# A change to a kernel

A Trainium2 kernel in raw Bass. Each change is traced through the code before it is run; then its result is given, and at the end why.

## The inputs

From the reference program:

~~~python
D_MODEL = 1024
BATCH = 1
SEQ = 1024
DEPTH = 2
CHUNK = 64
N_EVEN = (DEPTH + 1) // 2
N_ODD = DEPTH // 2
A_HEADS = 8
A_KV_HEADS = 2
A_HEAD_DIM = 64
A_WINDOW = 128
A_WIN_CHUNKS = A_WINDOW // CHUNK
ROPE_THETA = 10000.0
B_HEADS = 4
B_HEAD_DIM = 128
B_CONV = 4
NORM_EPS = 1e-6
C_WIDTH = D_MODEL
C_HEADS = 4
C_BLOCK = C_WIDTH // C_HEADS
C_CONV = 4
C_EXP = 8.0
N_GROUPS = 4
EXPERTS_PER_GROUP = 8
N_EXPERTS = N_GROUPS * EXPERTS_PER_GROUP
TOP_K_INNER = 2
D_EXPERT = 512
MOE_BLOCK = 128
DN_ALPHA = (2.0 * DEPTH) ** 0.25
DN_BETA = (8.0 * DEPTH) ** -0.25
LN_EPS = 1e-5
A_Q = A_HEADS * A_HEAD_DIM
A_KV = A_KV_HEADS * A_HEAD_DIM
B_W = B_HEADS * B_HEAD_DIM
HYB_IN = A_Q + 2 * A_KV + 4 * B_W + 2 * B_HEADS
HYB_MIX = A_Q + B_W
HYB_SPLITS = [A_Q, A_Q + A_KV, A_Q + 2 * A_KV, A_Q + 2 * A_KV + 3 * B_W,
              A_Q + 2 * A_KV + 4 * B_W, A_Q + 2 * A_KV + 4 * B_W + B_HEADS]
kernel_name = "hybrid_swa_deltanet_rglru_hmoe"
F32 = jnp.float32
~~~

The reference program's inputs, by name, type and shape:

~~~text
x: float32 [1, 1024, 1024]
positions: int32 [1, 1024]
hyb_w_in: float32 [1, 1024, 2824]
hyb_sinks: float32 [1, 8]
hyb_conv_w: float32 [1, 4, 1536]
hyb_a_log: float32 [1, 4]
hyb_dt_bias: float32 [1, 4]
hyb_norm_g: float32 [1, 128]
hyb_w_out: float32 [1, 1024, 1024]
rec_w_in: float32 [1, 1024, 2048]
rec_conv_w: float32 [1, 4, 1024]
rec_conv_b: float32 [1, 1024]
rec_w_a: float32 [1, 4, 256, 256]
rec_b_a: float32 [1, 1024]
rec_w_x: float32 [1, 4, 256, 256]
rec_b_x: float32 [1, 1024]
rec_lambda: float32 [1, 1024]
rec_w_out: float32 [1, 1024, 1024]
moe_rg_w: float32 [2, 1024, 4]
moe_rg_b: float32 [2, 4]
moe_re_w: float32 [2, 1024, 32]
moe_re_b: float32 [2, 32]
moe_w_gate: float32 [2, 32, 1024, 512]
moe_w_up: float32 [2, 32, 1024, 512]
moe_w_down: float32 [2, 32, 512, 1024]
ln_g: float32 [2, 2, 1024]
ln_b: float32 [2, 2, 1024]
~~~

## The kernel

This version passes the check below. Parts that the changes do not touch are left out, as marked.

~~~python
from contextlib import ExitStack
import numpy as np
import concourse.bass as bass
from concourse import mybir
from concourse.alu_op_type import AluOpType as ALU
ACT = mybir.ActivationFunctionType
F32 = mybir.dt.float32
F32R = mybir.dt.float32r
I32 = mybir.dt.int32
AX = mybir.AxisListType.X
P = 128
SEQ = 1024
D = 1024
NT = SEQ // P
KC = D // P
HALF = 512
A_HEADS, A_KV, A_HD = 8, 2, 64
# ... lines 18 to 20 left out
NORM_EPS, LN_EPS = 1e-6, 1e-5
ALPHA = 4.0 ** 0.25
# ... lines 23 to 25 left out
F = 512
# ... lines 27 to 35 left out
C_ID, C_UTRI, C_USTRICT, C_ONES = 0, P, 2 * P, 3 * P
# ... lines 37 to 45 left out
N_ROW = R_ROUTE + 2 * ROUTES
# ... lines 47 to 55 left out
    half = A_HD // 2
# ... lines 57 to 69 left out
    def __init__(self, eng, sem, base=0):
        self.eng, self.sem, self.base, self.n = eng, sem, base, 0
    def link(self, ins):
        self.n += 1
        ins.then_inc(self.sem, 1)
        self.eng.wait_ge(self.sem, self.base + self.n)
# ... lines 76 to 78 left out
        def sb(name, shape, dt=F32, scope=ctx):
            return scope.enter_context(nc.sbuf_tensor(name, shape, dt))
        def sb_both(name, shape, scope=ctx):
# ... lines 82 to 85 left out
        def sem(name):
            stage_sems.append(nc.alloc_semaphore(name))
            return stage_sems[-1]
# ... lines 89 to 92 left out
        h_dram = nc.dram_tensor("h_rows", (SEQ, D), F32, kind="Internal").ap()
        y_dram = nc.dram_tensor("expert_rows", (2 * SEQ, D), F32, kind="Internal").ap()
        ps = ctx.enter_context(nc.psum_tensor("ps", [P, 8, HALF], F32))
        h, h_r = sb_both("h", [P, NT, D])
        hT, hT_r = sb_both("hT", [P, KC, SEQ])
        cst = sb("cst", [P, N_CONST])
        rows = sb("rows", [P, N_ROW])
        gates = sb("gates", [P, 2, NT])
# ... lines 101 to 106 left out
        for layer in range(2):
# ... lines 108 to 125 left out
        self.nc, self.a, self.sb, self.sem = nc, a, sb, sem
        self.sb_both, self.h_r, self.hT_r = sb_both, h_r, hT_r
        self.ps, self.h, self.hT, self.cst, self.rows = ps, h, hT, cst, rows
        self.gates, self.src_idx, self.dst_idx, self.ctl = gates, src_idx, dst_idx, ctl
        self.h_dram, self.y_dram = h_dram, y_dram
    def c(self, at, n=P):
        return self.cst[:, at:at + n]
# ... lines 133 to 144 left out
    nc, a, sb, sem = m.nc, m.a, m.sb, m.sem
# ... lines 146 to 148 left out
    scope = ExitStack()
# ... lines 150 to 170 left out
def project(m, qT, kT, v_tok, z, bkq, vb, vb_r, beta, g_raw):
    nc, a, sb, sem, ps, hT = m.nc, m.a, m.sb, m.sem, m.ps, m.hT
    scope = ExitStack()
    with scope:
# ... lines 175 to 189 left out
        eps = sb("eps", [P, 1], scope=scope)
# ... lines 191 to 197 left out
        proj, evac, post, fin = sem("projected"), sem("evacuated"), sem("posted"), sem("finished")
        conv, silu = sem("convolved"), sem("activated")
        s_dve, s_act, rooted = sem("proj_dve"), sem("proj_act"), sem("proj_rooted")
        x_taken, x_split, w_taken, w_split = (sem(x) for x in ("x_taken", "x_split", "w_taken", "w_split"))
        ang, trig, soft_in, soft_out, zero = sem("angle"), sem("trig"), sem("soft_in"), sem("soft_out"), sem("padded")
        PI = float(np.float32(3.1415925))
        with nc.Block() as block:
            @block.sync
            def _(sp):
                sp.dma_start(w_vs[:], a["w_vs"]).then_inc(s_wv, 16)
                for q in range(4):
                    cols = slice(2 * q * P, 2 * (q + 1) * P)
                    sp.dma_start(hT[:, :, cols], a["xT"][:, :, cols]).then_inc(s_x[q], 16)
                sp.dma_start(m.cst[:], a["cst"]).then_inc(s_in, 16)
                sp.dma_start(m.rows[:], a["rows"].partition_broadcast(P)).then_inc(s_in, 16)
                sp.dma_start(pos, a["positions"].partition_broadcast(P)).then_inc(s_in, 16)
                sp.dma_start(conv_w[:], a["conv_w"]).then_inc(s_in, 16)
                sp.dma_start(w_z[:], a["w_z"]).then_inc(s_wz, 16)
                for n in range(N_CH):
                    if n >= 2:
                        sp.wait_ge(proj, 2 * NT + n - 1)
                    sp.dma_start(w_ch[:, n % 2], a["w_ch"][n]).then_inc(s_w[n % 2], 16)
            @block.tensor
            def _(pe):
# ... lines 222 to 235 left out
                def main(n):
                    pe.wait_ge(w_split, n + 1)
                    pe.wait_ge(evac, 2 * NT if n < 2 else 2 * NT + n - 1)
                    for c in range(KC):
                        if n == 0:
                            pe.wait_ge(x_split, c + 1)
                        for u in range(2):
                            cols = slice(u * HALF, (u + 1) * HALF)
# ... lines 244 to 273 left out
            def _(act):
# ... lines 275 to 307 left out
                def root(n):
                    act.wait_ge(post, n + 1)
                    act.wait_ge(fin, n)
                    act.activation(tmp.rearrange("p (u f) -> p u f", u=2), ps[:, 4 + 2 * (n % 2):6 + 2 * (n % 2), :],
                                   ACT.Sqrt, bias=eps[:, 0:1]).then_inc(rooted, 1)
# ... lines 313 to 333 left out
            def _(v):
# ... lines 335 to 346 left out
                for k, dst in enumerate((sin, cos)):
# ... lines 348 to 355 left out
                    last = v.tensor_scalar(dst, dst, PI, -PI, ALU.min, ALU.max)
# ... lines 357 to 402 left out
                for n in range(N_CH):
                    if n >= N_QK:
# ... lines 405 to 409 left out
                        for k in range(1, CONV):
                            ins = v.scalar_tensor_tensor(acc, raw[:, n % 2, k:k + SEQ], conv_w[:, i, k:k + 1], acc,
# ... lines 412 to 420 left out
def attention(m, qT, kT, v_tok, z, inverse):
    nc, sb, sem, ps, hT = m.nc, m.sb, m.sem, m.ps, m.hT
    scope = ExitStack()
    C = P // 2
    with scope:
# ... lines 426 to 429 left out
        scored, masked, maxed, expsink, expd, normed = (sem(f"att_{x}") for x in
            ("scored", "masked", "maxed", "expsink", "exp", "normed"))
        turned, p_out, mixed, y_done = (sem(f"att_{x}") for x in ("p_turned", "p_out", "pv_done", "y_done"))
        s_dve, s_v, before = sem("att_dve"), sem("att_v_back"), sem("att_v_zero")
        raw = lambda t: ps[:, 2 * (t % 2):2 * (t % 2) + 2, :].rearrange("p b (h w) -> p (b h) w", w=P)
        with nc.Block() as block:
            @block.sync
            def _(sp):
                sp.dma_start(v_back[C:, :, :], v_tok[0:C, :, :]).then_inc(s_v, 16)
                sp.dma_start(v_back[0:C, 1:, :], v_tok[C:, 0:NT - 1, :]).then_inc(s_v, 16)
                inverse.load(sp)
                inverse.store(sp)
            @block.gpsimd
            def _(pool):
                pool.memset(v_back[0:C, 0, :], 0.0).then_inc(before, 1)
                norm_g = m.rows[:, None, R_NORM:R_NORM + P].to_broadcast([P, B_HEADS, P])
                for t in range(NT):
                    zt = z[:, t, :].rearrange("p (h w) -> p h w", w=P)
                    pool.tensor_tensor(zt, zt, norm_g, ALU.mult)
# ... lines 449 to 497 left out
            def _(v):
# ... lines 499 to 512 left out
                def normalise(t):
                    mt = mx[:, t % 3]
                    v.wait_ge(expd, t + 1)
                    steps.link(v.tensor_tensor(mt[:, 2, :], mt[:, 2, :], mt[:, 1, :], ALU.add))
                    steps.link(v.reciprocal(mt[:, 3, :], mt[:, 2, :]))
                    v.tensor_tensor(s[:, t % 3], s[:, t % 3], mt[:, 3, :, None].to_broadcast([P, A_HEADS, P]), ALU.mult
                                    ).then_inc(normed, 1)
# ... lines 520 to 526 left out
            def _(act):
                def exps(t):
# ... lines 529 to 533 left out
                    for hd in range(A_HEADS):
                        src = raw(t)[:, hd] if t else s[:, 0, hd]
                        ins = act.activation(s[:, t % 3, hd], src, ACT.Exp, scale=A_HD ** -0.5,
                                             bias=mt[:, 0, hd:hd + 1], accum_out=mt[:, 2, hd:hd + 1])
# ... lines 538 to 556 left out
SUB = 32
def delta_keys(m, bkq, kbg, kg, attnT, beta, g_raw, Gc, glast, at_dram, bt_dram, s_sys):
    nc, sb, sem, ps = m.nc, m.sb, m.sem, m.ps
    scope = ExitStack()
    H = B_HEADS
    with scope:
# ... lines 563 to 568 left out
        summed, gc_out, bg_exp, bg_out, b_turned, bt_out = (sem(f"dk_{x}") for x in
# ... lines 570 to 575 left out
        span = lambda t: slice(t * P, (t + 1) * P)
        with nc.Block() as block:
# ... lines 578 to 634 left out
            def _(pool):
                for t in range(NT):
                    j = t % 2
                    pool.wait_ge(expd, t + 1)
                    pool.tensor_tensor(decay[:, j], decay[:, j], m.cst[:, None, C_UTRI:C_UTRI + P].to_broadcast([P, H, P]),
                                       ALU.mult).then_inc(masked, 1)
                    pool.wait_ge(gexp, t + 1)
                    pool.wait_ge(kk, t + 1)
                    pool.tensor_tensor(bkq[:, 1, :, span(t)], bkq[:, 1, :, span(t)], expg[:, j], ALU.mult).then_inc(qg_out, 1)
            @block.vector
            def _(v):
# ... lines 646 to 655 left out
                for t in range(NT):
# ... lines 657 to 667 left out
                    v.tensor_tensor(bkq[:, 0, :, span(t)], both[:, :, 0, :], decay[:, j], ALU.mult).then_inc(at_out, 1)
                    v.tensor_tensor(attnT[:, :, span(t)], both[:, :, 1, :], decay[:, j], ALU.mult).then_inc(attn_out, 1)
            @block.sync
            def _(sp):
                sp.wait_ge(bt_out, 1)
                sp.dma_start(bt_dram, bT[:]).then_inc(s_sys, 16)
                for t in range(NT):
                    sp.wait_ge(at_out, t + 1)
                    for b in range(P // SUB):
                        rows = slice(SUB * b, SUB * (b + 1))
                        cols = slice(t * P + SUB * b, t * P + SUB * (b + 1))
                        sp.dma_start(at_dram[t, :, b].rearrange("h j i -> j h i"), bkq[rows, 0, :, cols]).then_inc(s_sys, 16)
class Inverse:
    def __init__(self, m, scope, at_dram, bt_dram, t_dram, s_sys, s_inv):
        sb, sem = m.sb, m.sem
# ... lines 683 to 687 left out
        self.written, self.stored = s_sys, s_inv
        self.loaded, self.ready = sem("iv_in"), sem("iv_ready")
# ... lines 690 to 693 left out
    def store(self, sp):
        for k, x in enumerate((self.T, self.A)):
            sp.wait_ge(self.ready, k + 1)
            sp.dma_start(self.t_dram[k].rearrange("t h b i c -> (t h b) i c"), x[:]).then_inc(self.stored, 16)
# ... lines 698 to 704 left out
    def eliminate(self, v, steps, j):
        rows, cols = SUB - 1 - j, j + 1
# ... lines 707 to 710 left out
        ins = v.tensor_tensor(below, below, part, ALU.subtract)
        if j < SUB - 2:
            steps.link(ins)
        else:
            ins.then_inc(self.ready, 1)
    def turn(self, v):
        v.wait_ge(self.ready, 1)
        v.tensor_copy(self.A[:], self.T[:].rearrange("p i c -> p c i")).then_inc(self.ready, 1)
# ... lines 719 to 725 left out
def delta_net(m, z, bkq, vb, kbg, kg, attnT, beta, glast, t_dram, s_inv):
    nc, sb, sem, ps, hT = m.nc, m.sb, m.sem, m.ps, m.hT
    scope = ExitStack()
    H = B_HEADS
    PAIRS = NT // 2
    with scope:
# ... lines 732 to 738 left out
        eps = sb("dn_eps", [P, 1], scope=scope)
# ... lines 740 to 742 left out
        span = lambda t: slice(t * P, (t + 1) * P)
# ... lines 744 to 751 left out
        squared, rms_out, s_dve = sem("dn_squared"), sem("dn_rms"), sem("dn_dve")
# ... lines 753 to 755 left out
        with nc.Block() as block:
            @block.gpsimd
            def _(pool):
                for x in (T, TT):
                    pool.memset(x[:], 0.0).then_inc(zero, 1)
            @block.sync
            def _(sp):
                sp.wait_ge(s_inv, 32)
                sp.wait_ge(zero, 4)
                for t in range(NT):
                    j = t % 2
                    if t >= 2:
                        sp.wait_ge(t5_out, t - 1)
                    for b in range(P // SUB):
                        at = slice(SUB * b, SUB * (b + 1))
                        for k, x in enumerate((T, TT)):
                            sp.dma_start(x[at, j, :, at], t_dram[k, t, :, b].rearrange("h i c -> i h c")).then_inc(s_t[j], 16)
                    for b in range(0, P // SUB, 2):
                        rows = slice(SUB * b, SUB * (b + 1))
                        to = slice(SUB * (b + 1), SUB * (b + 2))
                        sp.dma_start(C5[rows, j, :, to], bkq[rows, 0, :, t * P + SUB * (b + 1):t * P + SUB * (b + 2)]
                                     ).then_inc(s_t[j], 16)
                    if t >= 2:
                        sp.wait_ge(x6_mm, t - 1)
                    sp.dma_start(C6[0:P // 2, j, :, P // 2:], bkq[0:P // 2, 0, :, t * P + P // 2:(t + 1) * P]).then_inc(s_c6[j], 16)
# ... lines 781 to 866 left out
            def _(v):
                steps = Steps(v, s_dve)
                for x in (C5, C6):
                    v.memset(x[:], 0.0).then_inc(zero, 1)
                v.memset(eps[:], NORM_EPS).then_inc(zeroed, 1)
                v.memset(state[:, 0], 0.0).then_inc(s_out, 1)
                def scale(t, mm, bank_of, dst, done):
                    v.wait_ge(mm, t + 1)
                    v.tensor_tensor(dst[:, t % 2], bank(bank_of(t)), col(beta[:, t]), ALU.mult).then_inc(done, 1)
# ... lines 876 to 888 left out
                def next_state(t):
# ... lines 890 to 893 left out
                    for hd in range(H):
                        ins = v.scalar_tensor_tensor(state[:, 1 - j, hd], state[:, j, hd], glast[:, t, hd:hd + 1],
                                                     head(KV, hd), ALU.mult, ALU.add)
                    ins.then_inc(s_out, 1)
                def finish(t):
# ... lines 899 to 902 left out
                    steps.link(v.reciprocal(ms[:, j], ms[:, j]))
                    steps.link(v.tensor_tensor(o[:, j], bank(OB(t)), col(ms[:, j]), ALU.mult))
                    v.tensor_tensor(o[:, j], o[:, j], z[:, t, :].rearrange("p (h w) -> p h w", w=P), ALU.mult).then_inc(y_out, 1)
                for p in range(PAIRS + 1):
                    join, use = stages(p)
                    for t in join:
                        scale(t, x5_mm, XB, X5, x5_out)
# ... lines 910 to 915 left out
                    for t in join:
                        scale(t, x6_mm, XB, X6, x6_out)
# ... lines 918 to 926 left out
            def _(act):
                act.wait_ge(zeroed, 1)
                def copy_uw(t):
# ... lines 930 to 933 left out
                    act.activation(wT[:, j], bank(XB(t)), ACT.Copy)
                    act.activation(u[:, j], bank(TB(t)), ACT.Copy).then_inc(uw_out, 1)
                def rms(t):
# ... lines 937 to 944 left out
                    act.activation(ms[:, j], ms[:, j], ACT.Sqrt, scale=1.0 / P, bias=eps[:, 0:1]).then_inc(rms_out, 1)
                def copy_y(t):
                    act.wait_ge(y_turned, t + 1)
                    act.activation(hT[:, 4:8, span(t)], bank(YB), ACT.Copy).then_inc(y_done, 1)
# ... lines 949 to 955 left out
                        copy_y(t)
def recurrent(m, gate):
    nc, a, sb, sem, ps, hT = m.nc, m.a, m.sb, m.sem, m.ps, m.hT
    scope = ExitStack()
    with scope:
        w_ch, w_lo = m.sb_both("rw_ch", [P, 2, KC, P], scope=scope)
        w_hi = sb("rw_hi", [P, 2, KC, P], F32R, scope=scope)
        x_hi = sb("rx_hi", [P, KC, SEQ], F32R, scope=scope)
        x_lo = m.hT_r
        r, i, root, den = (m.h[:, 2 * k:2 * k + 2, :] for k in range(4))
        w_ax = sb("w_ax", [P, 2, 4, 2, 2 * P], scope=scope)
# ... lines 967 to 972 stand in the diff
        s_dve, ax_mm, ax_out, decays, scanned = sem("r_dve"), sem("ax_mm"), sem("ax_out"), sem("r_decays"), sem("scanned")
# ... lines 974 to 983 stand in the diff
            @block.sync
# ... lines 985 to 990 stand in the diff
                    if n == 3:
                        sp.dma_start(w_ax[:], a["w_ax"]).then_inc(s_ax, 16)
            @block.tensor
            def _(pe):
                def project_chunk(n):
                    j = n % 2
                    pe.wait_ge(w_split, n + 1)
                    if n >= 2:
                        pe.wait_ge(evac, n - 1)
                    for c in range(KC):
                        if n == 0:
                            pe.wait_ge(x_split, c + 1)
                        for hf in range(2):
                            cols = slice(hf * HALF, (hf + 1) * HALF)
                            mm = three(pe, ps[:, 2 * j + hf, :], (w_hi[:, j, c, :], w_lo[:, j, c, :]),
                                       (x_hi[:, c, cols], x_lo[:, c, cols]), c == 0, c == KC - 1)
                    mm.then_inc(proj, 1)
                def gates_of(c):
                    hd, q = c // 2, c % 2
                    pe.wait_ge(conv, 2 * hd + 2)
                    for x in range(2):
                        if c:
                            pe.wait_ge(ax_out, 2 * c + x - 1)
                        for hf in range(2):
                            for kt in range(2):
                                mm = pe.matmul(ps[:, 4 + 2 * x + hf, :], w_ax[:, x, hd, kt, q * P:(q + 1) * P],
                                               xr[:, 2 * hd + kt, hf * HALF:(hf + 1) * HALF], start=(kt == 0), stop=(kt == 1))
# ... lines 1018 to 1025 left out
            def _(act):
                def take_w(n):
                    act.wait_ge(s_w[n % 2], 16 * (n // 2 + 1))
                    act.activation(w_hi[:, n % 2], w_ch[:, n % 2], ACT.Copy).then_inc(w_taken, 1)
                take_w(0)
                for c in range(KC):
                    act.activation(x_hi[:, c, :], hT[:, c, :], ACT.Copy).then_inc(x_taken, 1)
                take_w(1)
                act.wait_ge(lam_in, 1)
                act.activation(rate[:, 1, :], rate[:, 1, :], ACT.Exp, scale=-1.0).then_inc(lam_exp, 1)
                act.wait_ge(zero, 1)
                for n in range(KC):
                    act.wait_ge(proj, n + 1)
                    if n >= 2:
                        act.wait_ge(conv, n - 1)
                    act.activation(raw[:, n % 2, CONV - 1:].rearrange("p (u f) -> p u f", u=2),
                                   ps[:, 2 * (n % 2):2 * (n % 2) + 2, :], ACT.Copy).then_inc(evac, 1)
                    take_w(n + 2)
                act.wait_ge(rate_out, 1)
                for c in range(KC):
                    n, j = KC + c, c % 2
                    for x, dst in enumerate((r, i)):
                        act.wait_ge(ax_mm, 2 * c + x + 1)
                        if c >= 2:
                            act.wait_ge(scanned, c - 1)
                        act.activation(dst[:, j, :].rearrange("p (u f) -> p u f", u=2), ps[:, 4 + 2 * x:6 + 2 * x, :],
                                       ACT.Sigmoid, bias=vec[:, 5 + x, c:c + 1]).then_inc(ax_out, 1)
                    act.wait_ge(ax_out, 2 * c + 2)
                    act.activation(root[:, j, :], r[:, j, :], ACT.Tanh, scale=rate[:, 0, c:c + 1]).then_inc(tanhed, 1)
                    act.activation(r[:, j, :], r[:, j, :], ACT.Exp, scale=rate[:, 5, c:c + 1]).then_inc(decays, 1)
                    act.wait_ge(prepared, c + 1)
                    act.activation(root[:, j, :], root[:, j, :], ACT.Sqrt).then_inc(rooted, 1)
                    act.wait_ge(proj, n + 1)
                    if c == 5:
# ... lines 1060 to 1065 left out
            def _(v):
                steps = Steps(v, s_dve)
# ... lines 1068 to 1072 left out
                for c in range(KC):
                    v.wait_ge(x_taken, c + 1)
                    take_low(v, x_lo[:, c, :], hT[:, c, :], x_hi[:, c, :]).then_inc(x_split, 1)
# ... lines 1076 to 1085 left out
                for n in range(KC):
# ... lines 1087 to 1090 left out
                    for k in range(1, CONV):
                        ins = v.scalar_tensor_tensor(dst, raw[:, n % 2, k:k + SEQ], vec[:, k, n:n + 1], dst,
                                                     ALU.mult, ALU.add)
                        if k < CONV - 1:
                            steps.link(ins)
                    ins.then_inc(conv, 1)
# ... lines 1097 to 1101 left out
                for c in range(KC):
                    j = c % 2
                    s, hc = root[:, j, :], den[:, j, :]
# ... lines 1105 to 1112 left out
                    v.wait_ge(rooted, c + 1)
# ... lines 1114 to 1124 left out
class LayerNorm:
    def __init__(self, m, name, scope, g_row, b_row):
        self.h, self.g_row, self.b_row = m.h, g_row, b_row
        self.stats = m.sb(f"{name}_stats", [P, 2, 17], scope=scope)
        self.eps = m.sb(f"{name}_eps", [P, 1], scope=scope)
        self.varied, self.rooted, self.scaled, self.normed, self.gained, self.ready = (
            m.sem(f"{name}_{x}") for x in ("varied", "rooted", "scaled", "normed", "gained", "ready"))
    def statistics(self, v, steps, t):
        x, st = self.h[:, t, :], self.stats[:, t % 2]
        v.bn_stats(st[:, 0:6], x[:, 0:HALF])
        steps.link(v.bn_stats(st[:, 6:12], x[:, HALF:]))
        v.bn_aggr(st[:, 12:14], st[:, 0:12]).then_inc(self.varied, 1)
    def root(self, act, t):
        st = self.stats[:, t % 2]
        act.wait_ge(self.varied, t + 1)
        act.activation(st[:, 14:15], st[:, 13:14], ACT.Sqrt, bias=self.eps[:, 0:1]).then_inc(self.rooted, 1)
    def scale(self, v, steps, t):
        st = self.stats[:, t % 2]
        v.wait_ge(self.rooted, t + 1)
        steps.link(v.reciprocal(st[:, 15:16], st[:, 14:15]))
        v.scalar_tensor_tensor(st[:, 16:17], st[:, 12:13], -1.0, st[:, 15:16], ALU.mult, ALU.mult).then_inc(self.scaled, 1)
    def normalise(self, act, t):
        x, st = self.h[:, t, :], self.stats[:, t % 2]
        act.wait_ge(self.scaled, t + 1)
        act.activation(x, x, ACT.Identity, scale=st[:, 15:16], bias=st[:, 16:17]).then_inc(self.normed, 1)
    def gain(self, v, t):
        v.wait_ge(self.normed, t + 1)
        v.tensor_tensor(self.h[:, t, :], self.h[:, t, :], self.g_row, ALU.mult).then_inc(self.gained, 1)
    def shift(self, pool, t):
        pool.wait_ge(self.gained, t + 1)
        pool.tensor_tensor(self.h[:, t, :], self.h[:, t, :], self.b_row, ALU.add).then_inc(self.ready, 1)
def out_projection(m, layer, raw, landed, y):
    nc, a, sb, sem, ps, h, hT = m.nc, m.a, m.sb, m.sem, m.ps, m.h, m.hT
    scope = ExitStack()
    n_ = lambda x: f"{x}_o{layer}"
    with scope:
        w_out, w_lo = m.sb_both(n_("w_out"), [P, KC, D], scope=scope)
        w_hi = sb(n_("w_out_hi"), [P, KC, D], F32R, scope=scope)
        y_in, y_hi, y_lo = y
        if y_hi is None:
            y_hi = sb(n_("y_hi"), [P, KC, SEQ], F32R, scope=scope)
        ln = sb(n_("ln"), [P, 2, D], scope=scope)
        norm = LayerNorm(m, n_("norm"), scope, ln[:, 0, :], ln[:, 1, :])
        ready = norm.ready
# ... lines 1169 to 1171 left out
        s_ln, proj, summed, turned, out, stored, s_dve = (sem(n_(x)) for x in
# ... lines 1173 to 1176 left out
        with nc.Block() as block:
            @block.gpsimd
            def _(pool):
                pool.wait_ge(s_ln, 16)
                for t in range(NT):
                    norm.shift(pool, t)
            @block.sync
            def _(sp):
                for q in range(4):
                    sp.dma_start(w_out[:, 2 * q:2 * q + 2, :], a["w_out"][layer][:, 2 * q:2 * q + 2, :]).then_inc(s_w[q], 16)
                sp.dma_start(ln[:], a["ln"][layer, 0].partition_broadcast(P)).then_inc(s_ln, 16)
                sp.dma_start(w_route[:], a["w_route"][layer]).then_inc(s_wr, 16)
                residual = a["x"] if layer == 0 else m.h_dram
                sp.dma_start(h[:], residual.rearrange("(t p) d -> p t d", p=P)).then_inc(s_h, 16)
                for k in range(EARLY):
                    load_piece(sp, m, layer, 0, k, raw[:, k, :], landed[k])
                for t in range(NT):
                    sp.wait_ge(ready, t + 1)
                    sp.dma_start(m.h_dram[t * P:(t + 1) * P, :], h[:, t, :]).then_inc(stored, 16)
                sp.wait_ge(stored, 16 * NT)
            @block.tensor
            def _(pe):
                def turn(t):
                    pe.wait_ge(ready, t + 1)
                    if t >= 1:
                        pe.wait_ge(out, t)
                    for c in range(KC):
                        mm = pe.transpose(ps[:, 4 + c // 4, (c % 4) * P:(c % 4 + 1) * P], h[:, t, c::KC], m.c(C_ID))
                    mm.then_inc(turned, 1)
# ... lines 1206 to 1210 left out
                for t in range(NT):
                    rows = slice(t * P, (t + 1) * P)
                    pe.wait_ge(y_split, t + 1)
                    if t >= 2:
                        pe.wait_ge(summed, t - 1)
                    for c in range(KC):
                        if t == 0:
                            pe.wait_ge(w_split, c + 1)
                        for hf in range(2):
                            cols = slice(hf * HALF, (hf + 1) * HALF)
                            mm = three(pe, ps[:, 2 * (t % 2) + hf, :], (y_hi[:, c, rows], y_lo[:, c, rows]),
                                       (w_hi[:, c, cols], w_lo[:, c, cols]), c == 0, c == KC - 1)
                    mm.then_inc(proj, 1)
# ... lines 1224 to 1233 left out
            def _(v):
                steps = Steps(v, s_dve)
                steps.link(v.memset(norm.eps[:], LN_EPS))
                for kind, n in order:
                    if kind == "y":
                        v.wait_ge(y_taken, n + 1)
                        rows = slice(n * P, (n + 1) * P)
                        take_low(v, y_lo[:, :, rows], y_in[:, :, rows], y_hi[:, :, rows]).then_inc(y_split, 1)
# ... lines 1242 to 1244 left out
                v.wait_ge(s_ln, 16)
                v.wait_ge(s_h, 16)
                for t in range(NT):
                    v.wait_ge(proj, t + 1)
                    x = h[:, t, :].rearrange("p (u f) -> p u f", u=2)
                    v.scalar_tensor_tensor(x, x, ALPHA, ps[:, 2 * (t % 2):2 * (t % 2) + 2, :], ALU.mult, ALU.add
                                           ).then_inc(summed, 1)
                    v.wait_ge(summed, t + 1)
# ... lines 1253 to 1256 left out
            def _(act):
                for kind, n in order:
                    if kind == "y":
                        rows = slice(n * P, (n + 1) * P)
                        act.activation(y_hi[:, :, rows], y_in[:, :, rows], ACT.Copy).then_inc(y_taken, 1)
                    else:
                        act.wait_ge(s_w[n // 2], 16)
                        act.activation(w_hi[:, n, :], w_out[:, n, :], ACT.Copy).then_inc(w_taken, 1)
                for t in range(NT + 1):
                    if t < NT:
                        norm.root(act, t)
                        norm.normalise(act, t)
                    if t:
                        act.wait_ge(turned, t)
                        act.activation(hT[:, :, (t - 1) * P:t * P],
                                       ps[:, 4:6, :].rearrange("p b (c w) -> p (b c) w", w=P), ACT.Copy).then_inc(out, 1)
# ... lines 1273 to 1276 left out
        src, steps = w.rearrange("e (p c) f -> p (e c) f", c=KC), KC // 2
    else:
        src, steps = w.rearrange("e (c p) f -> p (e c) f", c=FC), FC // 2
    at = (k % 2) * steps
    sp.dma_start(dst.rearrange("p (c f) -> p c f", c=steps), src[:, at:at + steps, :]).then_inc(landed, 16)
def router(m, layer):
    nc, a, sb, sem, ps, hT, cst = m.nc, m.a, m.sb, m.sem, m.ps, m.hT, m.cst
    scope = ExitStack()
    n_ = lambda x: f"{x}_r{layer}"
    with scope:
# ... lines 1287 to 1301 left out
        s_exp, exp_out, onehots, prefixed, s_dve, assigned, tabled = (sem(n_(x)) for x in
            ("exp_in", "exp_out", "onehots", "prefixed", "dve", "assigned", "tabled"))
        with nc.Block() as block:
            @block.tensor
            def _(pe):
                pe.wait_ge(onehots, 1)
                flat = both[:].rearrange("p t e -> p (t e)")
                pe.matmul(ps[:, 1, 0:NT * EXPERTS], m.c(C_USTRICT), flat, start=True, stop=True)
                pe.matmul(ps[:, 2, 0:NT * EXPERTS], m.c(C_ONES), flat, start=True, stop=True).then_inc(prefixed, 1)
                pe.wait_ge(assigned, 1)
                for x in range(2):
                    for t in range(NT):
                        mm = pe.matmul(ps[:, 3, 0:TABLE], slot[:, x, t, :], blk[:, x, t, :],
                                       start=(x + t == 0), stop=(x == 1 and t == NT - 1))
                mm.then_inc(tabled, 1)
            @block.scalar
            def _(act):
                act.wait_ge(s_exp, 1)
                act.activation(g4[:, 1], g4[:, 1], ACT.Exp).then_inc(exp_out, 1)
                act.wait_ge(s_exp, 2)
                act.activation(k[:, 5, :], k[:, 5, :], ACT.Exp).then_inc(exp_out, 1)
            @block.vector
            def _(v):
# ... lines 1325 to 1411 left out
                val, none, row = tab[:, 0, :], tab[:, 1, :], tab[:, 2, :]
# ... lines 1413 to 1419 left out
def expert_blocks(m, layer, raw, landed):
    nc, a, sb, sem, ps, cst, hT = m.nc, m.a, m.sb, m.sem, m.ps, m.cst, m.hT
    scope = ExitStack()
    n_ = lambda x: f"{x}_e{layer}"
    with scope:
# ... lines 1425 to 1464 left out
        with nc.Block() as block:
# ... lines 1466 to 1527 left out
            def _(pe):
# ... lines 1529 to 1533 left out
                def into_hidden(j, p, bank, c0):
                    pe.wait_ge(split, p.number() + 1)
                    for c in range(c0, c0 + 4):
                        cols = slice((c - c0) * F, (c - c0 + 1) * F)
# ... lines 1538 to 1540 left out
                def out_of_hidden(p, c0):
                    pe.wait_ge(split, p.number() + 1)
                    for c in range(c0, c0 + 2):
                        for half in range(2):
                            at = (c - c0) * D + half * HALF
                            cols = slice(at, at + HALF)
                            mm = three(pe, ps[:, 6 + half, :], (hid_hi[:, c, :], hid_lo[:, c, :]),
                                       (w_hi[:, p.split, cols], w_lo[:, p.split, cols]), c == 0, c == FC - 1)
                    mm.then_inc(used, 1)
                def turn_hidden(b):
                    pe.wait_ge(hid_out, b + 1)
                    for c in range(FC):
                        mm = pe.transpose(ps[:, 4, c * P:(c + 1) * P], hid[:, c * P:(c + 1) * P], m.c(C_ID))
# ... lines 1554 to 1580 left out
            def _(act):
                def take(p):
# ... lines 1583 to 1585 left out
                    act.activation(w_hi[:, p.split, :], ring[p.raw], ACT.Copy).then_inc(taken, 1)
                def take_x(b, j):
                    act.wait_ge(x_turned, b + 1)
                    act.activation(x_hi[:, j].rearrange("p c w -> p (c w)"), ps[:, 0:2, :].rearrange("p b f -> p (b f)"),
                                   ACT.Copy).then_inc(x_high, 1)
                def take_hidden(b):
                    act.wait_ge(h_turned, b + 1)
                    act.activation(hid_hi[:].rearrange("p c w -> p (c w)"), ps[:, 4, :], ACT.Copy).then_inc(h_high, 1)
                def copy_y(b, j, done):
                    act.wait_ge(used, done)
                    act.wait_ge(y_free, b + 1)
                    act.activation(y[:, j, :], ps[:, 6:8, :].rearrange("p b f -> p (b f)"), ACT.Copy).then_inc(y_out, 1)
# ... lines 1598 to 1644 left out
                    if not first(q, j):
                        rest(Piece(q, j, 4))
                        rest_hidden(b - 1)
                        rest(Piece(q, j, 5))
                    rest_x(b + 1, 1 - j)
                rest_x(0, 0)
                r = every_block(v, body)
                multiply(2 * r + 1, 12 * r + 8)
                rest(Piece(r, 2, 0))
                rest_hidden(2 * r + 1)
                rest(Piece(r, 2, 1))
def combine(m, layer, out):
# ... lines 1657 to 1730 stand in the diff
            moe_w_down, ln_g, ln_b):
    def by_row(w):
        return w.reshape(P, KC, w.shape[-1])
    def tiles(w):
        return by_row(w).reshape(P, KC, -1, P).transpose(2, 0, 1, 3)
    w = hyb_w_in[0]
    q = w[:, 0:512].reshape(D, 2, 4, A_HD).transpose(0, 2, 1, 3).reshape(D, 512)
    ch = np.concatenate([q, w[:, 512:640], w[:, 768:2304]], axis=1)
    cols = lambda v: v.reshape(KC, P).T
    rec = rec_w_in[0]
    out = {
        "x": x[0],
# ... lines 1743 to 1745 left out
        "rows": np.concatenate([hyb_sinks[0], hyb_a_log[0], hyb_dt_bias[0], hyb_norm_g[0],
                                moe_rg_b[0], moe_re_b[0], moe_rg_b[1], moe_re_b[1]]),
        "w_ch": tiles(ch),
        "w_vs": by_row(np.concatenate([w[:, 640:768], w[:, 2816:2824]], axis=1)),
        "w_z": by_row(w[:, 2304:2816]),
        "conv_w": hyb_conv_w[0].T.reshape(12, P, CONV).transpose(1, 0, 2),
        "w_out": np.stack([hyb_w_out[0], rec_w_out[0]]).reshape(2, KC, P, D).transpose(0, 2, 1, 3),
        "rec_w_ch": tiles(np.concatenate([rec[:, D:], rec[:, :D]], axis=1)),
        "rec_vec": np.stack([cols(v) for v in (*rec_conv_w[0], rec_conv_b[0], rec_b_a[0], rec_b_x[0], rec_lambda[0])], axis=1),
        "w_ax": np.stack([rec_w_a[0], rec_w_x[0]]).reshape(2, 4, 2, P, 2 * P).transpose(3, 0, 1, 2, 4),
        "w_route": np.concatenate([moe_rg_w, moe_re_w], axis=2).reshape(2, P, KC, ROUTES),
        "moe_w_gate": moe_w_gate,
# ... lines 1758 to 1763 stand in the diff
    from concourse import bacc
    from concourse.bass_utils import run_bass_kernel_spmd
    arrays = lay_out(**{k: np.asarray(v) for k, v in inputs.items()})
    nc = bacc.Bacc("TRN2", target_bir_lowering=False, num_devices=1)
    a = {k: nc.dram_tensor(f"in_{k}", v.shape, mybir.dt.from_np(v.dtype), kind="ExternalInput").ap() for k, v in arrays.items()}
    out = nc.dram_tensor("out", (1, SEQ, D), F32, kind="ExternalOutput").ap()
    program(nc, a, out)
    r = run_bass_kernel_spmd(nc, [{f"in_{k}": v for k, v in arrays.items()}], core_ids=[0])
    return r.results[0]["out"]
~~~

## The check

Each version is built for the chip and then run in the instruction-level simulator with its race detector on. The run must end, and the outputs must be finite and agree with the reference within bounds. A version can fail by a data race, a semaphore race, a deadlock, NaN or inf, wrong values, a read of memory that it has not written, or a refusal by the build. The simulator fills memory that was never written with NaN and refuses most reads of bytes that still belong to an earlier tile. The race detector takes semaphore waits and drains, with what follows from them, as order. Queue order serves between TensorE's matmuls and transposes, except in the row-tile case below; on another engine it does not order a compute instruction's write after an earlier compute instruction's read, whatever the distance. It also counts as data races, when nothing orders them, two engines on one PSUM bank and 32-partition quadrant, reads included; two matmuls from different row tiles of one tiling mode into one bank and quadrant; and two Pool instructions in which different Q7 cores both read or both write the same 16 partitions, the cores being counted from each operand's start partition. A wait on an engine's compute instruction covers its earlier compute instructions. Most reads of SBUF or PSUM bytes last written under another tensor's name are refused, padding included.

## Change 1, to the kernel above

~~~diff
--- before.py
+++ after.py
@@ -967,6 +967,8 @@
         vec = sb("rec_vec", [P, 8, KC], scope=scope)
         rate = sb("rate", [P, 6, KC], scope=scope)
         xr = sb("xr", [P, KC, SEQ], scope=scope)
+        row = sb("row", [P, 2, D], scope=scope)
+        ln = sb("rec_ln", [P, 2, D], scope=scope)
         raw = gate[:, 5:KC, :].rearrange("p c s -> p (c s)")[:, 0:2 * (CONV - 1 + SEQ)].rearrange("p (j s) -> p j s", j=2)
         s_vec, s_ax, s_w = sem("vec_in"), sem("ax_in"), [sem(f"rw_in{j}") for j in range(2)]
         proj, evac, conv, zero = sem("r_proj"), sem("r_evac"), sem("r_conv"), sem("r_zero")
@@ -974,10 +976,31 @@
         x_taken, x_split, w_taken, w_split = (sem(x) for x in ("rx_taken", "rx_split", "rw_taken", "rw_split"))
         lam_in, lam_exp, rate_out, rooted, prepared = (sem(x) for x in ("lam_in", "lam_exp", "rate_out", "rooted", "prepared"))
         driven, gated, tanhed = sem("r_driven"), sem("r_gated"), sem("r_tanhed")
+        s_ln, s_row = sem("rec_ln_in"), [sem(f"row_in{j}") for j in range(2)]
+        row_out, gained, shifted = [sem(f"row_out{j}") for j in range(2)], sem("row_gained"), sem("row_shifted")
         N = 2 * KC
         with nc.Block() as block:
             @block.gpsimd
             def _(pool):
+                def load_row(t):
+                    pool.dma_start(row[:, t % 2, :], m.h_dram[t * P:(t + 1) * P, :]).then_inc(s_row[t % 2], 16)
+                pool.wait_ge(proj, 1)
+                for t in range(2):
+                    load_row(t)
+                pool.wait_ge(s_ln, 16)
+                for t in range(NT):
+                    x = row[:, t % 2, :]
+                    pool.wait_ge(s_row[t % 2], 16 * (t // 2 + 1))
+                    pool.tensor_tensor(x, x, ln[:, 0, :], ALU.mult).then_inc(gained, 1)
+                    pool.wait_ge(gained, t + 1)
+                    pool.tensor_tensor(x, x, ln[:, 1, :], ALU.add).then_inc(shifted, 1)
+                    pool.wait_ge(shifted, t + 1)
+                    pool.dma_start(m.h_dram[t * P:(t + 1) * P, :], x).then_inc(row_out[t % 2], 16)
+                    if 0 < t < NT - 1:
+                        pool.wait_ge(row_out[(t - 1) % 2], 16 * ((t - 1) // 2 + 1))
+                        load_row(t + 1)
+                for j in range(2):
+                    pool.wait_ge(row_out[j], 16 * (NT // 2))
                 for c in range(KC):
                     pool.wait_ge(ax_out, 2 * c + 2)
                     pool.tensor_tensor(i[:, c % 2, :], i[:, c % 2, :], xr[:, c, :], ALU.mult).then_inc(driven, 1)
@@ -985,6 +1008,8 @@
             def _(sp):
                 sp.dma_start(vec[:], a["rec_vec"]).then_inc(s_vec, 16)
                 for n in range(N):
+                    if n == 2:
+                        sp.dma_start(ln[:], a["ln"][0, 1].partition_broadcast(P)).then_inc(s_ln, 16)
                     if n >= 2:
                         sp.wait_ge(proj, n - 1)
                     sp.dma_start(w_ch[:, n % 2], a["rec_w_ch"][n]).then_inc(s_w[n % 2], 16)
@@ -1657,74 +1682,152 @@
     nc, a, sb, sem, ps, h, hT = m.nc, m.a, m.sb, m.sem, m.ps, m.h, m.hT
     scope = ExitStack()
     n_ = lambda x: f"{x}_c{layer}"
+    last = out is not None
     with scope:
-        ln = sb(n_("ln"), [P, 2, D], scope=scope)
-        y = sb(n_("y"), [P, 4, 2, D], scope=scope)
-        norm = LayerNorm(m, n_("norm"), scope, ln[:, 0, :], ln[:, 1, :])
-        ready = norm.ready
-        s_y = [sem(n_(f"y_in{q}")) for q in range(4)]
-        s_ln, weighted, summed, turned, copied, stored, s_dve = (sem(n_(x)) for x in
-            ("ln_in", "weighted", "summed", "turned", "ht_out", "stored", "dve"))
-        dest = m.h_dram if out is None else out[0]
+        y = sb(n_("y"), [P, NT, 2, D], scope=scope)
+        diag = sb(n_("diag"), [P, NT, 2, P], scope=scope)
+        ln = sb(n_("ln"), [P, 2, D], scope=scope) if last else None
+        ln_col = None if last else sb(n_("ln_col"), [P, 2, KC], scope=scope)
+        stats = sb(n_("stats"), [P, 2, 17], scope=scope)
+        eps = sb(n_("eps"), [P, 1], scope=scope)
+        s_y = [[sem(n_(f"y{k}_in{t}")) for k in range(2)] for t in range(NT)]
+        s_ln, spread, mixed, summed, varied, rooted, scaled, normed = (sem(n_(x)) for x in
+            ("ln_in", "spread", "mixed", "summed", "varied", "rooted", "scaled", "normed"))
+        gained, ready, turned, copied, high_out, stored, s_dve = (sem(n_(x)) for x in
+            ("gained", "ready", "turned", "ht_out", "high_out", "stored", "dve"))
+        LAST = NT - 1
+        span = lambda t: slice(t * P, (t + 1) * P)
+        half = lambda hf: slice(hf * HALF, (hf + 1) * HALF)
         with nc.Block() as block:
-            @block.gpsimd
-            def _(pool):
-                pool.wait_ge(s_ln, 16)
-                for t in range(NT):
-                    norm.gain(pool, t)
-                    norm.shift(pool, t)
+            if last:
+                @block.gpsimd
+                def _(pool):
+                    pool.wait_ge(s_ln, 16)
+                    for t in range(LAST):
+                        pool.wait_ge(gained, t + 1)
+                        pool.tensor_tensor(h[:, t, :], h[:, t, :], ln[:, 1, :], ALU.add).then_inc(ready, 1)
             @block.sync
             def _(sp):
-                sp.dma_start(ln[:], a["ln"][layer, 1].partition_broadcast(P)).then_inc(s_ln, 16)
-                rows = m.y_dram.rearrange("(k t p) d -> t p k d", k=2, p=P)
+                rows = m.y_dram.rearrange("(k t p) d -> t k p d", k=2, p=P)
                 for t in range(NT):
-                    if t >= 4:
-                        sp.wait_ge(summed, t - 3)
-                    sp.dma_start(y[:, t % 4], rows[t]).then_inc(s_y[t % 4], 16)
-                    if t >= 3:
-                        sp.wait_ge(ready, t - 2)
-                        sp.dma_start(dest[(t - 3) * P:(t - 2) * P, :], h[:, t - 3, :]).then_inc(stored, 16)
-                for t in range(NT - 3, NT):
-                    sp.wait_ge(ready, t + 1)
-                    sp.dma_start(dest[t * P:(t + 1) * P, :], h[:, t, :]).then_inc(stored, 16)
-                sp.wait_ge(stored, 16 * NT)
+                    for k in range(2):
+                        sp.dma_start(y[:, t, k, :], rows[t, k]).then_inc(s_y[t][k], 16)
+                    if t == 0:
+                        if last:
+                            sp.dma_start(ln[:], a["ln"][layer, 1].partition_broadcast(P)).then_inc(s_ln, 16)
+                        else:
+                            sp.dma_start(ln_col[:], a["ln_mid"]).then_inc(s_ln, 16)
+                if not last:
+                    for t in range(NT):
+                        sp.wait_ge(normed, t + 1)
+                        sp.dma_start(m.h_dram[span(t), :], h[:, t, :]).then_inc(stored, 16)
+                    sp.wait_ge(stored, 16 * NT)
+                else:
+                    for t in range(LAST):
+                        sp.wait_ge(ready, t + 1)
+                        sp.dma_start(out[0][span(t), :], h[:, t, :]).then_inc(stored, 16)
+                    for hf in range(2):
+                        sp.wait_ge(ready, NT + hf)
+                        sp.dma_start(out[0][span(LAST), half(1 - hf)], h[:, LAST, half(1 - hf)]).then_inc(stored, 16)
+                    sp.wait_ge(stored, 16 * (NT + 1))
+            @block.tensor
+            def _(pe):
+                def mix(t):
+                    pe.wait_ge(spread, t + 1)
+                    for hf in range(2):
+                        if t >= 2:
+                            pe.wait_ge(summed, 2 * (t - 2) + hf + 1)
+                        for k in range(2):
+                            if hf == 0:
+                                pe.wait_ge(s_y[t][k], 16)
+                            mm = pe.matmul(ps[:, 2 * (t % 2) + hf, :], diag[:, t, k, :], y[:, t, k, half(hf)],
+                                           start=(k == 0), stop=(k == 1))
+                        mm.then_inc(mixed, 1)
+                def turn(t):
+                    pe.wait_ge(normed, t + 1)
+                    if t == LAST:
+                        pe.wait_ge(normed, t + 2)
+                    if t >= 2:
+                        pe.wait_ge(copied, t - 1)
+                    for c in range(KC):
+                        mm = pe.transpose(ps[:, 4 + 2 * (t % 2) + c // 4, (c % 4) * P:(c % 4 + 1) * P], h[:, t, c::KC], m.c(C_ID))
+                    mm.then_inc(turned, 1)
+                for t in range(NT):
+                    mix(t)
+                    if t >= 2 and not last:
+                        turn(t - 2)
+                if not last:
+                    turn(LAST - 1)
+                    turn(LAST)
             @block.vector
             def _(v):
                 steps = Steps(v, s_dve)
-                steps.link(v.memset(norm.eps[:], LN_EPS))
-                v.wait_ge(s_ln, 16)
+                link = steps.link
+                link(v.memset(eps[:], LN_EPS))
                 for t in range(NT):
-                    x = h[:, t, :]
-                    v.wait_ge(weighted, t + 1)
-                    v.wait_ge(s_y[t % 4], 16 * (t // 4 + 1))
-                    steps.link(v.scalar_tensor_tensor(x, y[:, t % 4, 0, :], m.gates[:, 0, t:t + 1], x, ALU.mult, ALU.add))
-                    v.scalar_tensor_tensor(x, y[:, t % 4, 1, :], m.gates[:, 1, t:t + 1], x, ALU.mult, ALU.add
-                                           ).then_inc(summed, 1)
-                    v.wait_ge(summed, t + 1)
-                    norm.statistics(v, steps, t)
-                    norm.scale(v, steps, t)
-            @block.tensor
-            def _(pe):
-                for t in range(NT if out is None else 0):
-                    pe.wait_ge(ready, t + 1)
-                    if t >= 2:
-                        pe.wait_ge(copied, t - 1)
-                    for c in range(KC):
-                        mm = pe.transpose(ps[:, 2 * (t % 2) + c // 4, (c % 4) * P:(c % 4 + 1) * P], h[:, t, c::KC], m.c(C_ID))
-                    mm.then_inc(turned, 1)
+                    for k in range(2):
+                        ins = v.tensor_scalar(diag[:, t, k, :], m.c(C_ID), m.gates[:, k, t:t + 1], None, ALU.mult)
+                    ins.then_inc(spread, 1)
+                def gain(t, cols=slice(0, D)):
+                    v.tensor_tensor(h[:, t, cols], h[:, t, cols], ln[:, 0, cols], ALU.mult).then_inc(gained, 1)
+                def scale_last(st):
+                    v.wait_ge(scaled, NT)
+                    v.tensor_scalar(h[:, LAST, HALF:], h[:, LAST, HALF:], st[:, 15:16], st[:, 16:17], ALU.mult, ALU.add
+                                    ).then_inc(normed, 1)
+                for t in range(NT):
+                    st = stats[:, t % 2]
+                    for hf in range(2):
+                        x = h[:, t, half(hf)]
+                        v.wait_ge(mixed, 2 * t + hf + 1)
+                        v.scalar_tensor_tensor(x, x, ALPHA, ps[:, 2 * (t % 2) + hf, :], ALU.mult, ALU.add).then_inc(summed, 1)
+                        v.wait_ge(summed, 2 * t + hf + 1)
+                        ins = v.bn_stats(st[:, 6 * hf:6 * hf + 6], x)
+                    link(ins)
+                    v.bn_aggr(st[:, 12:14], st[:, 0:12]).then_inc(varied, 1)
+                    if t and last:
+                        if t == 1:
+                            v.wait_ge(s_ln, 16)
+                        v.wait_ge(normed, t)
+                        gain(t - 1)
+                    v.wait_ge(rooted, t + 1)
+                    link(v.reciprocal(st[:, 15:16], st[:, 14:15]))
+                    v.scalar_tensor_tensor(st[:, 16:17], st[:, 12:13], -1.0, st[:, 15:16], ALU.mult, ALU.mult).then_inc(scaled, 1)
+                scale_last(st)
+                v.wait_ge(normed, NT + 1)
+                if last:
+                    for n, cols in enumerate((half(1), half(0))):
+                        gain(LAST, cols)
+                        v.wait_ge(gained, LAST + n + 1)
+                        v.tensor_tensor(h[:, LAST, cols], h[:, LAST, cols], ln[:, 1, cols], ALU.add).then_inc(ready, 1)
+                else:
+                    v.wait_ge(s_ln, 16)
+                    v.wait_ge(turned, NT)
+                    for c in range(4, KC):
+                        ins = v.tensor_scalar(hT[:, c, span(LAST)], ps[:, 7, (c - 4) * P:(c - 3) * P],
+                                              ln_col[:, 0, c:c + 1], ln_col[:, 1, c:c + 1], ALU.mult, ALU.add)
+                    ins.then_inc(high_out, 1)
             @block.scalar
             def _(act):
+                if not last:
+                    act.wait_ge(s_ln, 16)
+                def evict(t):
+                    act.wait_ge(turned, t + 1)
+                    for c in range(KC if t < LAST else 4):
+                        ins = act.activation(hT[:, c, span(t)], ps[:, 4 + 2 * (t % 2) + c // 4, (c % 4) * P:(c % 4 + 1) * P],
+                                             ACT.Identity, scale=ln_col[:, 0, c:c + 1], bias=ln_col[:, 1, c:c + 1])
+                    ins.then_inc(copied, 1)
                 for t in range(NT):
-                    act.activation(h[:, t, :], h[:, t, :], ACT.Copy, scale=ALPHA).then_inc(weighted, 1)
-                for t in range(NT + 1):
-                    if t < NT:
-                        norm.root(act, t)
-                        norm.normalise(act, t)
-                    if t and out is None:
-                        act.wait_ge(turned, t)
-                        act.activation(hT[:, :, (t - 1) * P:t * P],
-                                       ps[:, 2 * ((t - 1) % 2):2 * ((t - 1) % 2) + 2, :].rearrange("p b (c w) -> p (b c) w", w=P),
-                                       ACT.Copy).then_inc(copied, 1)
+                    st = stats[:, t % 2]
+                    act.wait_ge(varied, t + 1)
+                    act.activation(st[:, 14:15], st[:, 13:14], ACT.Sqrt, bias=eps[:, 0:1]).then_inc(rooted, 1)
+                    act.wait_ge(scaled, t + 1)
+                    cols = half(0) if t == LAST else slice(0, D)
+                    act.activation(h[:, t, cols], h[:, t, cols], ACT.Identity, scale=st[:, 15:16], bias=st[:, 16:17]
+                                   ).then_inc(normed, 1)
+                    if t and not last:
+                        evict(t - 1)
+                if not last:
+                    evict(LAST)
 def lay_out(x, positions, hyb_w_in, hyb_sinks, hyb_conv_w, hyb_a_log, hyb_dt_bias, hyb_norm_g,
             hyb_w_out, rec_w_in, rec_conv_w, rec_conv_b, rec_w_a, rec_b_a, rec_w_x, rec_b_x,
             rec_lambda, rec_w_out, moe_rg_w, moe_rg_b, moe_re_w, moe_re_b, moe_w_gate, moe_w_up,
@@ -1758,6 +1861,7 @@
         "moe_w_up": moe_w_up,
         "moe_w_down": moe_w_down,
         "ln": np.stack([ln_g, ln_b], axis=2),
+        "ln_mid": np.stack([ln_g[0, 1], ln_b[0, 1]]).reshape(2, P, KC).transpose(1, 0, 2),
     }
     return {k: np.ascontiguousarray(v) for k, v in out.items()}
 def kernel(**inputs):
~~~

### Trace

1. Hunks in order.
- Recurrent, allocations: adds `row` [P,2,D] and `rec_ln` [P,2,D], both F32.
- Recurrent, pool: adds `s_ln`, `s_row`, `row_out`, `gained` and `shifted`. The pool loads `h_dram` rows, applies gain and shift, and stores them back.
- Recurrent, sync: adds the `ln` load at `n == 2`.
- Combine: rewritten with `y` [P,NT,2,D], `diag` [P,NT,2,P], `ln` or `ln_col`, banks 0-3 for mixing and 4-7 for turning. Its semaphores include `normed`, `ready`, `gained` and `scaled`.
- lay_out: adds `ln_mid`.

2. Space in recurrent. Does the growth of 16 KiB fit? Bytes per partition of tensors live there:
- `h` [P,8,1024] F32 takes 32768 and `hT` takes 32768.
- `w_ch`/`w_lo` [P,2,8,128], counted once as two views, takes 8192. `w_hi` takes 8192.
- `x_hi` takes 32768 and `xr` takes 32768.
- `w_ax` [P,2,4,2,256] has 4096 elements, so 16384.
- `r, i, root, den` are slices of `m.h`, and `x_lo` is `m.hT_r`; neither costs anything.

3. Is `gate` a further tensor? It is a parameter, allocated in lines left out. `raw = gate[:, 5:KC, :]` and its rearrange to `(c s)`, cut to 2*(3+1024)=2054 elements, show chunk rows of SEQ. It must live beside `h` (filled by r, i, root, den), `hT` (x and x_lo), `x_hi` and `xr`. It therefore has its own bytes: 8*1024*4 = 32768, taking F32 as `raw` and the ScalarE copies suggest. The sum is 32768*5 + 8192*2 + 16384 = 196608, exactly 192 KiB.

4. The smaller residents. `cst` has at least 4*P columns, since `C_ONES` is 3*P and `m.c` takes 128 columns: at least 2048 bytes. `rows` holds sinks 8, a_log 4, dt_bias 4, norm_g 128 and two sets of 36 routes, so 216 values or 864 bytes. `gates` is 64, `vec` 8*8*4 = 256, and `rate` 6*8*4 = 192. These come to at least 3424. Before the change recurrent held at least 200032 bytes, below about 208 KiB.

5. After the change: `row` 2*1024*4 = 8192 and `rec_ln` 8192 give 216416 bytes, before the index tensors and padding. The Trainium skill (SBUF page) gives 224 KiB active per partition less 16 KiB of DMA-descriptor scratch, so about 208 KiB = 212992. The overrun is at least 3424 bytes. `bacc.Bacc("TRN2", target_bir_lowering=False, num_devices=1)` names no option that shrinks the scratch, and the pool queue now issues DMAs that need it. Does anything in recurrent shrink to pay for this? The hunk only adds. The one soft point is `gate`, whose allocation is unseen. If it is 32 KiB, the allocation does not fit.

6. Recurrent pool flow, taken as built. `wait_ge(proj, 1)` needs chunk 0 only. `s_ln` is loaded at n=2, before the sync's `wait_ge(proj, 1)`. Loads of rows 0 and 1 go to slots 0 and 1. At t=0 there is gain, wait, shift, wait, store, and no load. At t=1, `wait_ge(row_out[0], 16)` precedes load 2 into slot 0. At t=6, `wait_ge(row_out[1], 48)` precedes load 7 into slot 1. At t=7 there is no load. The last waits are 64 on both, matching four stores each. The DMA-after-compute waits on `shifted` close the read-after-write. `driven` comes later, but the row work does not depend on `ax_out`, so no cycle forms.

7. Combine mixing. `diag.T @ y` scales each row by its gate, because diag is symmetric. Start and stop cover k=0 and k=1. For t=2, half 0, `wait_ge(summed, 1)` frees bank 0. Half 1 waits for 2 and frees bank 1. For t=7, half 1, the wait is 12, which is tile 5, half 1. The matching VectorE count `2*t+hf+1` agrees. `spread` orders diag and `s_y[t][k]` orders y. K is 128 rows and N is 512, one bank.

8. Statistics. Is the first half's `bn_stats` covered before `bn_aggr`? `link(ins)` waits on the second, and a wait covers earlier instructions of that engine. Reuse of `st` slots at t+2 needs ScalarE's reads at t done. `rooted` t+2 comes after `normed` t, but `bn_stats` at t+2 comes earlier. `v.wait_ge(rooted, t + 2)` in the iteration for t+1 follows ScalarE's normalise of t in program order, and that wait covers it. Closed.

9. Does `normed` stay countable? ScalarE increments it eight times, with the eighth covering only columns 0:512 of tile 7. `scale_last` adds one from VectorE after `scaled` 8. Both depend on `scaled` 8 and are unordered with each other. PE waits for 8 and then 9, so tile 7 is safe to turn. The sync queue in layer 0 runs `sp.wait_ge(normed, t + 1)`; at t=7 that is 8, followed by the store of all of `h[:, 7, :]`. Either engine's increment can meet it, while the other half may still be being written. That is a semaphore race and a data race with it.

10. `ready` in layer 1. Pool increments it seven times. VectorE's first `ready` follows `gained` 8, its own, and nothing orders it after pool's seventh. `sp.wait_ge(ready, 7)` can be met by six from pool and one from VectorE. A second mixed count of the same kind as step 9.

11. Eviction. ScalarE uses banks 4/5 or 6/7. For LAST it takes c 0-3, bank 6, while VectorE takes bank 7. The banks are distinct, and both wait for `turned` 8. `copied` t-1 before turn(t) frees the pair. `ln_mid` reshaped (P, KC) matches `h[:, t, c::KC]`, where the partition is index // KC. Column scale and bias reproduce the gain and shift, and the rows in `h_dram` are completed in recurrent.

12. Weighing. Steps 9 and 10 would be met only in a run. The space sum of step 5 is met while building, on every schedule. The forecast is a refusal for lack of SBUF when recurrent's tensors are allocated. Should more than 208 KiB be available, the mixed `normed` count at tile 7 would be next.

Verdict before the run: the build refuses it (chance of passing: 4 in 100).

### Result

The version failed with a semaphore race.

~~~text
SemaphoreRace: SP (I-6417) waits for semaphore $179 normed_c0 >= 8, which can be met by DVE (I-6701) (incremented it to 8) and also by Activation (I-6797) (incremented it to 9): on hardware the wait may pass after either.
~~~

## Trying a fix

Step 9 found this: `normed_c0 >= 8` is SP's wait (I-6417) at tile 7, DVE's increment (I-6701) is `scale_last`'s, and Activation's (I-6797) is its eighth. Each engine gets its own count, so both halves stay parallel. PE's wait for 8 and step 10's `ready` share the slip.

~~~diff
--- before.py
+++ after.py
@@ -1696,4 +1696,5 @@
         gained, ready, turned, copied, high_out, stored, s_dve = (sem(n_(x)) for x in
             ("gained", "ready", "turned", "ht_out", "high_out", "stored", "dve"))
+        high_normed, high_ready = sem(n_("high_normed")), sem(n_("high_ready"))
         LAST = NT - 1
         span = lambda t: slice(t * P, (t + 1) * P)
@@ -1721,4 +1722,6 @@
                     for t in range(NT):
                         sp.wait_ge(normed, t + 1)
+                        if t == LAST:
+                            sp.wait_ge(high_normed, 1)
                         sp.dma_start(m.h_dram[span(t), :], h[:, t, :]).then_inc(stored, 16)
                     sp.wait_ge(stored, 16 * NT)
@@ -1728,5 +1731,5 @@
                         sp.dma_start(out[0][span(t), :], h[:, t, :]).then_inc(stored, 16)
                     for hf in range(2):
-                        sp.wait_ge(ready, NT + hf)
+                        sp.wait_ge(high_ready, hf + 1)
                         sp.dma_start(out[0][span(LAST), half(1 - hf)], h[:, LAST, half(1 - hf)]).then_inc(stored, 16)
                     sp.wait_ge(stored, 16 * (NT + 1))
@@ -1747,5 +1750,5 @@
                     pe.wait_ge(normed, t + 1)
                     if t == LAST:
-                        pe.wait_ge(normed, t + 2)
+                        pe.wait_ge(high_normed, 1)
                     if t >= 2:
                         pe.wait_ge(copied, t - 1)
@@ -1774,5 +1777,5 @@
                     v.wait_ge(scaled, NT)
                     v.tensor_scalar(h[:, LAST, HALF:], h[:, LAST, HALF:], st[:, 15:16], st[:, 16:17], ALU.mult, ALU.add
-                                    ).then_inc(normed, 1)
+                                    ).then_inc(high_normed, 1)
                 for t in range(NT):
                     st = stats[:, t % 2]
@@ -1794,10 +1797,11 @@
                     v.scalar_tensor_tensor(st[:, 16:17], st[:, 12:13], -1.0, st[:, 15:16], ALU.mult, ALU.mult).then_inc(scaled, 1)
                 scale_last(st)
-                v.wait_ge(normed, NT + 1)
+                v.wait_ge(normed, NT)
+                v.wait_ge(high_normed, 1)
                 if last:
                     for n, cols in enumerate((half(1), half(0))):
                         gain(LAST, cols)
                         v.wait_ge(gained, LAST + n + 1)
-                        v.tensor_tensor(h[:, LAST, cols], h[:, LAST, cols], ln[:, 1, cols], ALU.add).then_inc(ready, 1)
+                        v.tensor_tensor(h[:, LAST, cols], h[:, LAST, cols], ln[:, 1, cols], ALU.add).then_inc(high_ready, 1)
                 else:
                     v.wait_ge(s_ln, 16)
~~~

After the patch `normed` is ScalarE's alone and ends at 8, `ready` is the pool's and ends at 7, and the new `high_normed` and `high_ready` are VectorE's, ending at 1 and 2. SP, PE and VectorE wait on both halves of tile 7. Two semaphores are added per `combine`, which likely fit. The main risk is a fault in the added row work of `recurrent` that the first one hid; none shows in the printed lines. Chance of passing: 88 in 100.

The patched version failed with a data race.

~~~text
RaceCondition: Single-core race (core 0)
WRITE(gelu_6842) without proper synchronization with prior op READ(rec_ln) which is Pool instruction #202, but this WRITE is only synchronized with Pool instructions through #172.
Prior Instruction I-6906 :  PL TensorTensor wait:S[row_in1]>=64 out=[dt.float32@row_set+1024:[[2048, 128], [1, 1024]]] in=[dt.float32@row_set+1024:[[2048, 128], [1, 1024]], dt.float32@rec_ln_set:[[2048, 128], [1, 1024]]] op=AluOpType.mult  update:S[row_gained]++1
Current Instruction I-7925 : ACT Activation wait:S[r_proj]>=9 out=[dt.float32@gelu_6842_set:[[8192, 128], [1, 1024]]] in=[dt.float32@ps_set:[[4096, 128], [1, 1024]], 0, 1, 0] func=ActivationFunctionType.Gelu_apprx_tanh  update:S[r_evac]++1
~~~

### A second try, on top of the first

The first fault is gone, and one that it hid shows in `recurrent`. The write is Activation's I-7925, the gelu of chunk 0 (`r_proj` >= 9) into `gelu_6842`, likely the caller's tensor passed as `gate`. The prior read is the pool's I-6906, the gain of row tile 7 (`row_in1` >= 64), from `rec_ln`. The two share bytes; the placing is left out. The change added `ln` and its reads, and pairs no wait in ScalarE's gate loop with them: Pool is known there through #172 only, the read is #202. After tile 7 `rec_ln` and `row` are dead, so order suffices: before its first gelu write ScalarE needs `shifted` 8 and both `row_out` at 64, the stores included, in case `row` shares bytes too. Moving tensors would rest on unprinted addresses.

~~~diff
--- before.py
+++ after.py
@@ -1081,4 +1081,8 @@
                     act.wait_ge(prepared, c + 1)
                     act.activation(root[:, j, :], root[:, j, :], ACT.Sqrt).then_inc(rooted, 1)
+                    if c == 0:
+                        act.wait_ge(shifted, NT)
+                        for q in range(2):
+                            act.wait_ge(row_out[q], 16 * (NT // 2))
                     act.wait_ge(proj, n + 1)
                     if c == 5:
~~~

The pool's eight additions and all eight stores now precede every gelu write, so the shared bytes are free by then. The counts are final ones, 8 and 64 each, so no other increment can meet them. No cycle forms: the row work needs only `proj` 1, `s_ln` and its own DMAs. The risk is that the overlap reaches an earlier write that these waits do not cover, or that the second `combine` hides a further fault. Chance of passing: 80 in 100.

The patched version passed the check.

The run confirms both repairs together; the patched version was not run on a chip. The fault is cured: `shifted` at 8 covers every read of `rec_ln`. The two `row_out` waits are more order than the message asks for, a guess at where `row` lies, as the text says. Given up is the overlap of ScalarE's first gelu with the later row tiles. Both halves of tile 7 stay parallel. The `ready` split was not tested alone.

## Why change 1 failed

The first rule comes from the message: a wait must not be satisfiable by different increments that nothing orders. Before the change `normed` was ScalarE's alone, in `LayerNorm.normalise`, and `ready` was the pool's alone.

The second rule is the check's: a write must be ordered, by waits or drains and what follows from them, after an earlier read of the same bytes on another engine, whatever names the two tensors bear. Before the change `recurrent` had no `rec_ln` to read. With the change, ScalarE's gate loop waited, before its gelu of chunk 0, for nothing that covers the end of the pool's row work.

A chip could be harmed by the first fault (not run). The store covers all of `h[:, t, :]`, and passing on one half's count lets it copy the other half while that half is unnormalised or still being written. The Trainium skill's overview page says that engines run in parallel and synchronise only through semaphores.

The trace in hindsight. Step 9 found the reported race, with its wait and both incrementers. Step 12, resting on the sum of step 5, then ranked it second, behind a refusal for space that did not occur.

The sum in steps 2 to 5 recounts to 216416 bytes. It holds 32768 bytes that step 3 gave to `gate`, "It therefore has its own bytes", although no allocation of `gate` is printed. Step 5 named `gate` as the soft point, yet step 12 dropped that condition and had the sum met "on every schedule". The build accepted the version. The second message gives `gelu_6842` 8192 elements per partition, which fits the size of 32768 bytes, but has it share bytes with `rec_ln`. If it is `gate`, as is likely, its bytes were not its own, and the sum counts the shared ones twice.

The same assumption hid the second race. Step 6 followed the row work for order within itself and for a cycle, and looked for no other tensor over its bytes; the printed lines alone do not show one.

Step 10's mixed `ready` is likely a further race: SP's wait for 7 can be met by VectorE's increment. The patched version lacks it, having `high_ready`. Steps 9 and 10 rested wholly on printed lines and should have led.

Step 8 is sound: its `v.wait_ge(rooted, t + 2)` is the printed `v.wait_ge(rooted, t + 1)` as it reads in the iteration for t+1.

To carry over. When a change splits one tile's work between two engines that both increment one counter, list who can supply each awaited value; if neither engine waits for the other, a wait for a value that either one's increment can reach first is ambiguous. Do not rank a space sum resting on an unprinted allocation above a race seen in printed lines, and do not take such a tensor's bytes to be its own: new tensors may share them and then need order.
